# A change to a kernel

A Trainium2 kernel in raw Bass. Each change is traced through the code before it is run; then its result is given, and at the end why.

## The inputs

From the reference program:

~~~python
D_MODEL = 1024
BATCH = 1
SEQ = 256
DEPTH = 2
GRID_W = 64
CTX_LEN = 256
ROPE_THETA = 10000.0
NORM_EPS = 1e-6
SUBLN_EPS = 1e-5
LN_EPS = 1e-5
Q_BLOCK = 128
A_GROUPS = 8
A_WIDTH = D_MODEL // 2
A_GROUP_DIM = A_WIDTH // A_GROUPS
A_CHUNK = 128
B_HEADS = 4
B_HEAD_DIM = 64
B_V_DIM = 2 * B_HEAD_DIM
B_WIDTH = B_HEADS * B_V_DIM
B_QK = B_HEADS * 2 * B_HEAD_DIM
EVEN_IN = 3 * A_WIDTH + 2 * B_QK + 2 * B_WIDTH
EVEN_MIX = A_WIDTH + B_WIDTH
EVEN_SPLITS = (A_WIDTH, 2 * A_WIDTH, 3 * A_WIDTH, 3 * A_WIDTH + B_QK,
               3 * A_WIDTH + 2 * B_QK, 3 * A_WIDTH + 2 * B_QK + B_WIDTH)
C_HEADS = 8
C_NOPE = 128
C_ROPE = 64
C_V = 128
C_Q_RANK = 256
C_KV_RANK = 128
C_WIDTH = C_HEADS * C_V
ODD_IN = C_Q_RANK + C_KV_RANK + C_ROPE + C_WIDTH
ODD_SPLITS = (C_Q_RANK, C_Q_RANK + C_KV_RANK, C_Q_RANK + C_KV_RANK + C_ROPE)
N_EVEN = (DEPTH + 1) // 2
N_ODD = DEPTH // 2
F32 = jnp.float32
GLA_HEADS = 4
GLA_VW = D_MODEL // 2
GLA_DV = GLA_VW // GLA_HEADS
GLA_LORA = 16
def setup_inputs(seed=0):
    out = dict(first_inputs(seed))
    for name, value in second_inputs(seed + 1).items():
        if name != "x":
            out[name + "_2"] = value
    return out
def setup_inputs(seed=0):
    import zlib
    import numpy as np
    out = dict(_drawn_inputs(seed))
    spreads = {}
    factors = {'norm_w': 4.775,
     'ada_b': 3.534,
     'a_bs': 7.172,
     'a_ln_w': 7.886,
     'a_ln_b': 8.0,
     'b_lq1': 4.838,
     'b_lk1': 2.781,
     'b_lq2': 200.0,
     'b_lk2': 4.395,
     'b_subln_w': 6.906,
     'c_q_norm_w': 8.0,
     'c_kv_norm_w': 8.0,
     'gla_a_b_2': 4.827,
     'gla_norm_g_2': 4.761,
     'rwkv_w2_2': 8.0,
     'rwkv_a0_2': 3.099,
     'rwkv_k_k_2': 3.323,
     'rwkv_lnx_g_2': 2.803,
     'rwkv_lnx_b_2': 4.949}
    for name, (base, spread) in spreads.items():
        noise = np.random.default_rng([zlib.crc32(name.encode()), seed]).standard_normal(out[name].shape)
        drawn = base * np.exp(spread * noise) if base else spread * noise
        out[name] = __import__('jax').numpy.asarray(drawn.astype(out[name].dtype))
    for name, factor in factors.items():
        out[name] = (out[name] * factor).astype(out[name].dtype)
    return out
~~~

## The kernel

This version passes the check below. Parts that the changes do not touch are left out, as marked.

~~~python
import math
from contextlib import ExitStack, contextmanager
import numpy as np
import concourse.bass as bass
from concourse import mybir
F32 = mybir.dt.float32
F32R = mybir.dt.float32r
BF16 = mybir.dt.bfloat16
U32 = mybir.dt.uint32
ALU = mybir.AluOpType
ACT = mybir.ActivationFunctionType
AX_X = mybir.AxisListType.X
P = 128
D = 1024
KC = D // P
T = 256
TC = 512
SLOT = 2048
SLOTS = 4
WB = SLOT // KC
PARTS = 4
PART = SLOT // PARTS
BANK = 512
BANKS = 8
A_W, A_G = 512, 8
B_H, B_D, B_V = 4, 64, 128
C_H, C_N, C_R, C_V, C_Q, C_KV = 8, 128, 64, 128, 256, 128
G_H, G_K, G_V, G_LORA, G_TAU = 4, 64, 128, 16, 16.0
# ... lines 29 to 49 left out
def constants():
    i = np.arange(P)
    tiles = lambda a: np.concatenate([a[:P], a[P:]], -1)
    parts = {
        "ident": np.eye(P),
        "ones": np.ones((P, P)),
        "headones": (i[:, None] // 64 == i[None, :] // 64) * 1.0,
# ... lines 57 to 62 stand in the diff
    parts["axcos"], parts["axsin"] = tiles(ca), tiles(sa)
    c, s = rope_tables(S_D)
    parts["cosA"], parts["sinA"] = tiles(c), tiles(s)
    c, s = rope_tables(I_D)
    parts["cosI"], parts["sinI"] = tiles(c), tiles(s)
# ... lines 68 to 71 left out
    at, off = {}, 0
    for name, a in parts.items():
        at[name] = (off, a.shape[1])
        off += a.shape[1]
    return np.concatenate(list(parts.values()), 1).astype(np.float32), at
def masks():
# ... lines 78 to 80 left out
    parts = {"before": chunk & (a < b), "upto": chunk & (a <= b)}
# ... lines 82 to 87 left out
    at, off = {}, 0
    for name, x in parts.items():
        at[name] = (off, x.shape[1])
        off += x.shape[1]
    return np.concatenate(list(parts.values()), 1).astype(np.uint32), at
CONST, CONST_AT = constants()
# ... lines 94 to 104 left out
ROW_AT, _o = {}, 0
for _n, _w in ROWS:
    ROW_AT[_n] = (_o, _w)
    _o += _w
NROWS = _o
class Steps:
    def __init__(self, sem):
        self.sem, self.n = sem, 0
    def step(self, ins):
        ins.then_inc(self.sem, 1)
        self.n += 1
        return self.n
    def settle(self, eng, n=None):
        eng.wait_ge(self.sem, self.n if n is None else n)
def spread(ap, axis, n):
    a = ap.unsqueeze(axis)
    shape = list(a.shape)
    shape[axis] = n
    return a.broadcast_to(shape)
class Core:
    def __init__(self, nc, ctx, dram):
# ... lines 126 to 128 left out
        self.ident = self.sb("ident", [P, P])
        self.cols = self.sb("cols", [P, COLS2])
        self.ring = [self.sb(f"ring{s}", [P, SLOT]) for s in range(SLOTS)]
        self.bank = [ctx.enter_context(nc.psum_tensor(f"bank{b}", [P, BANK], F32)) for b in range(BANKS)]
        self.landed = [self.sem(f"weights_landed{s}") for s in range(SLOTS)]
        self.filled = self.sem("bank_filled")
        self.drained = {"act": self.sem("act_drained"), "dve": self.sem("dve_drained")}
        self.nfilled = 0
        self.hi = [self.sb(f"w_hi{i}", [P, PART], F32R) for i in range(PARTS)]
        self.lo = [self.sb(f"w_lo{i}", [P, PART], F32R) for i in range(PARTS)]
        self.hi_ready, self.lo_ready, self.consumed = self.sem("w_hi_ready"), self.sem("w_lo_ready"), self.sem("w_consumed")
        self.nparts = 0
        self.split_ahead = 0
        self.ndrained = {"act": 0, "dve": 0}
# ... lines 143 to 148 left out
        self.free_at = []
        self.fed = 0
        self.taken = 0
    def sb(self, name, shape, dt=F32):
        self.made[name] = self.made.get(name, 0) + 1
        if self.made[name] > 1:
            name = f"{name}_{self.made[name]}"
        return self.ctx.enter_context(self.nc.sbuf_tensor(name, shape, dt))
# ... lines 157 to 162 left out
    def sem(self, name):
        return self.whole.enter_context(self.nc.semaphore(name))
    def col(self, name, i=0, n=1):
        o = COL_AT[name][0] + i
        return self.cols[:, o:o + n] if o < COLS2 else self.cols1[:, o - COLS2:o - COLS2 + n]
    def feed(self, sync, count):
        end = min(len(self.plan), self.taken_before + count + SLOTS)
        while self.fed < end:
            b = self.fed
            if b >= SLOTS:
                sync.wait_ge(*self.free_at[b - SLOTS])
            src, n = self.plan[b]
# ... lines 175 to 177 left out
            sync.dma_start(dst, src).then_inc(self.landed[b % SLOTS], 16)
            self.fed += 1
    def ask_root(self, dve, x, scale, eps, src=None):
        dve.tensor_scalar(x, x if src is None else src, scale, eps, ALU.mult, ALU.add).then_inc(self.radicand, 1)
# ... lines 182 to 191 left out
    def take(self, pe):
        b = self.taken
        pe.wait_ge(self.landed[b % SLOTS], 16 * (b // SLOTS + 1))
# ... lines 195 to 198 left out
class Fills:
    def __init__(self, k, owners):
        self.k, self.owners = k, owners
        self.base = k.nfilled
        self.dbase = dict(k.ndrained)
        seen = dict(self.dbase)
        self.count = []
        for o in owners:
            seen[o] += 1
            self.count.append((o, seen[o]))
        k.ndrained.update(seen)
    def bank(self, n):
        return self.k.bank[n % BANKS]
    def wait_free(self, pe, n):
        if n >= BANKS:
            owner, count = self.count[n - BANKS]
            pe.wait_ge(self.k.drained[owner], count)
    def wait_drained(self, eng, n):
        owner, count = self.count[n]
        eng.wait_ge(self.k.drained[owner], count)
    def fill(self, ins):
        ins.then_inc(self.k.filled, 1)
        self.k.nfilled += 1
    def wait_full(self, eng, n):
        eng.wait_ge(self.k.filled, self.base + n + 1)
# ... lines 224 to 246 stand in the diff
        act.wait_ge(k.landed[b % SLOTS], 16 * (b // SLOTS + 1))
        if g >= PARTS:
            act.wait_ge(k.consumed, g - PARTS + 1)
        act.activation(k.hi[g % PARTS][:, 0:n], src, ACT.Copy).then_inc(k.hi_ready, 1)
    def low(self, eng, h):
# ... lines 252 to 254 left out
        src, n = self.source(h)
        eng.wait_ge(k.hi_ready, g + 1)
        eng.tensor_tensor(k.lo[g % PARTS][:, 0:n], src, k.hi[g % PARTS][:, 0:n].bitcast(F32), ALU.subtract).then_inc(k.lo_ready, 1)
    def parts(self, pe, h):
        k, g, w = self.k, self.h0 + h, self.widths[h // PARTS]
        pe.wait_ge(k.hi_ready, g + 1)
        pe.wait_ge(k.lo_ready, g + 1)
# ... lines 262 to 265 left out
    def wait_done(self, eng, h):
        eng.wait_ge(self.k.consumed, self.h0 + h + 1)
class Ahead:
    def __init__(self, k):
        self.split = Split(k, [k.plan[k.taken][1] // KC], ahead=True)
        k.split_ahead = PARTS
    def high(self, act):
        for h in range(PARTS):
            self.split.high(act, h)
# ... lines 275 to 287 stand in the diff
                seen[owner(b, i)] += 1
            counts.append(dict(seen))
        k.ndrained.update(seen)
        if beside:
            beside.begin(counts, loaded, 16 * len(loads))
        @block.tensor
        def _(pe):
            if norm:
                norm.tensor(pe)
            for b in range(n):
# ... lines 298 to 303 stand in the diff
                    w = split.parts(pe, PARTS * b + part)
                    if norm and b == 0:
                        norm.wait_chunk(pe, KC // PARTS * (part + 1) - 1)
                    for i, (kind, arg) in enumerate(outs(b)):
# ... lines 308 to 322 left out
        def program(name, eng):
            act, low = name == "act", name == low_on
            if norm and act:
                norm.squares(eng)
            for b in range(-1, n):
                for h in range(PARTS * (b + 1), PARTS * (b + 2)):
                    if h < PARTS * n and act:
                        split.high(eng, h)
                    if h < PARTS * n and low:
                        split.low(eng, h)
                if norm and b == -1 and name != "pool":
                    (norm.scalar if act else norm.vector)(eng)
                if b >= 0 and name != "pool":
                    for i in range(len(outs(b))):
# ... lines 337 to 342 stand in the diff
        def _(act):
            program("act", act)
        @block.vector
# ... lines 346 to 348 left out
        def _(pool):
            program("pool", pool)
        @block.sync
# ... lines 352 to 358 stand in the diff
    if kind == "act":
        return eng.activation(dst, src, func)
    return eng.tensor_copy(dst, src)
def plan_columns(k, w, c0, c1):
    for c in range(c0, c1, WB):
        n = min(WB, c1 - c)
        k.plan.append((w.rearrange("(k p) n -> p k n", p=P)[:, :, c:c + n], KC * n))
def setup(k):
    nc, d = k.nc, k.d
    k.h = k.sb("residual", [P, KC, TC])
    k.ones = k.sb("ones", [P, P])
    k.cols1 = k.sb("cols1", [P, NCOLS - COLS2])
    loaded = k.sem("setup_loaded")
    with nc.Block() as block:
# ... lines 373 to 379 left out
        def _(act):
            o = CONST_AT["ident"][0]
            act.dma_start(k.ident[:, :], d["const"][:, o:o + P]).then_inc(loaded, 16)
            o = CONST_AT["ones"][0]
            act.dma_start(k.ones[:, :], d["const"][:, o:o + P]).then_inc(loaded, 16)
# ... lines 385 to 398 stand in the diff
            @block.scalar
            def _(act):
                k.act.step(act.activation(cond[:, :, :].rearrange("p k c -> p (k c)"), k.col("cond", 0, 16), ACT.Silu))
                k.act.settle(act)
                act.activation(parts[:, :, 0:2], cond[:, :, :], ACT.Copy).then_inc(ready, 1)
                for h in range(PARTS * n):
# ... lines 405 to 411 stand in the diff
                pe.wait_ge(ready, 2)
                for b in range(n):
                    if 2 <= b < KC + 2:
                        rms.sum(pe, b - 2)
                    if b >= MOD_BANKS:
                        pe.wait_ge(k.drained["dve"], k.ndrained["dve"] + b - MOD_BANKS + 1)
                    for part in range(PARTS):
                        hi, lo = split.parts(pe, PARTS * b + part)
                        for c in range(KC // PARTS):
                            cc = KC // PARTS * part + c
                            pe.matmul(k.bank[b % MOD_BANKS][0:4, 0:WB], parts[:, cc, :], hi[:, c, :], start=(cc == 0), stop=False,
                                      skip_group_check=True)
# ... lines 424 to 438 stand in the diff
                    if b < n:
                        for part in range(PARTS):
# ... lines 441 to 465 stand in the diff
        self.squared, self.summed, self.scaled, self.rounded, self.ready = (
            k.sem(f"{s}_{layer}") for s in ("squared", "summed", "scaled", "rounded", "normed"))
        self.rstd = rstd[:, 0:tokens]
    def square(self, act, c):
        act.activation(self.work[:, c, 0:self.tokens], self.k.h[:, c, 0:self.tokens], ACT.Square).then_inc(self.squared, 1)
    def sum(self, pe, c):
        pe.wait_ge(self.squared, c + 1)
        mm = pe.matmul(self.k.bank[7][:, 0:self.tokens], self.k.ones[:, :], self.work[:, c, 0:self.tokens], start=(c == 0), stop=(c == KC - 1))
        if c == KC - 1:
            mm.then_inc(self.summed, 1)
    def stats(self, dve):
        k = self.k
        dve.wait_ge(self.summed, 1)
        k.ask_root(dve, self.rstd, 1.0 / D, 1e-6, k.bank[7][:, 0:self.tokens])
# ... lines 480 to 486 stand in the diff
            k.root(act, self.rstd)
        done = []
        for c in range(KC + 1):
            if c < KC:
# ... lines 491 to 494 left out
                else:
                    for s in range(self.tokens // T):
                        o = self.work[:, c, s * T:s * T + T]
                        k.act.step(act.activation(o, o, ACT.Identity, bias=k.mod[:, self.layer, c, s:s + 1],
                                                  scale=k.mod[:, self.layer, 8 + c, s:s + 1]))
                done.append(k.act.n)
            if c >= 1:
                k.act.settle(act, done[c - 1])
                act.activation(self.out[0][:, c - 1, 0:self.tokens], self.work[:, c - 1, 0:self.tokens], ACT.Copy).then_inc(self.rounded, 1)
    def vector(self, dve):
        k, n = self.k, self.tokens
# ... lines 506 to 511 stand in the diff
            if c >= 2:
                dve.wait_ge(self.rounded, c - 1)
                dve.tensor_tensor(lo[:, c - 2, 0:n], self.work[:, c - 2, 0:n], hi[:, c - 2, 0:n].bitcast(F32), ALU.subtract).then_inc(self.ready, 1)
    def wait_chunk(self, pe, c):
        pe.wait_ge(self.ready, c + 1)
def alone(k, norm):
    with k.nc.Block() as block:
        k.begin()
        ahead = Ahead(k)
# ... lines 521 to 537 left out
class EarlySquares:
    def __init__(self, k, rms, name):
        self.k, self.rms = k, rms
        n = rms.tokens
        self.sq, self.acc = k.sb(f"sq_{name}", [P, 2, n]), k.sb(f"sq_acc_{name}", [P, n])
        self.squared, self.added = k.sem(f"chunks_squared_{name}"), k.sem(f"squares_added_{name}")
    def begin(self, counts, loaded, n_loaded):
        self.steps = self.k.dve.n
        self.drained = [c["dve"] for c in counts]
    def tensor(self, pe, b):
        if b < KC // 2:
            return
        k, bank = self.k, self.k.bank[7][:, 0:self.rms.tokens]
        pe.wait_ge(self.added, KC - 3)
        pe.matmul(bank, k.ones[:, :], self.acc[:, :], start=True, stop=False)
        for j in range(2):
            pe.wait_ge(self.squared, KC - 1 + j)
            mm = pe.matmul(bank, k.ones[:, :], self.sq[:, j, :], start=False, stop=j == 1)
        mm.then_inc(self.rms.summed, 1)
    def scalar(self, act, b):
        k, n = self.k, self.rms.tokens
        act.wait_ge(k.dve.sem, self.steps + n // T * (b + 1))
        act.wait_ge(k.drained["dve"], self.drained[b])
        if b:
            act.wait_ge(self.added, 2 * b - 1)
        for j in range(2):
            act.activation(self.sq[:, j, :], k.h[:, 2 * b + j, 0:n], ACT.Square).then_inc(self.squared, 1)
    def vector(self, dve, b):
        if b == KC // 2 - 1:
            return
        dve.wait_ge(self.squared, 2 * b + 2)
        if b == 0:
            dve.tensor_tensor(self.acc[:, :], self.sq[:, 0, :], self.sq[:, 1, :], ALU.add).then_inc(self.added, 1)
        else:
            for j in range(2):
                dve.wait_ge(self.added, 2 * b - 1 + j)
                dve.tensor_tensor(self.acc[:, :], self.acc[:, :], self.sq[:, j, :], ALU.add).then_inc(self.added, 1)
    def gpsimd(self, pool, b):
        pass
class Totals:
    def __init__(self, k, name):
        self.k = k
        self.acc = k.small_f32[:, KC * T:(KC + 2) * T].rearrange("p (c t) -> p c t", c=2)
        self.summed, self.added = k.sem(f"ln_totals_{name}"), k.sem(f"pairs_added_{name}")
    def begin(self, counts, loaded, n_loaded):
        self.counts = counts
    def tensor(self, pe, b):
        if b < KC // 2:
            return
        k = self.k
        pe.wait_ge(self.added, 2)
        for j in range(2):
            pe.matmul(k.bank[6][:, 0:T], k.ones[:, :], self.acc[:, j, :], start=j == 0, stop=False)
        pe.wait_ge(k.drained["dve"], self.counts[b - 1]["dve"])
        for j in range(2):
            mm = pe.matmul(k.bank[6][:, 0:T], k.ones[:, :], k.y[:, KC - 2 + j, :], start=False, stop=j == 1)
        mm.then_inc(self.summed, 1)
    def scalar(self, act, b):
        pass
    def vector(self, dve, b):
        k, y = self.k, self.k.y
        if b < KC // 2 - 1:
            at = slice(2 * b + 2, 2 * b + 4)
            k.dve.step(dve.tensor_tensor(y[:, at, :], k.xh[:, at, :].bitcast(F32), k.xl[:, at, :].bitcast(F32), ALU.add))
        if b in (1, 2):
            dve.wait_ge(k.drained["dve"], self.counts[b]["dve"])
            if b == 2:
                dve.wait_ge(self.added, 1)
            dve.tensor_tensor(self.acc, y[:, 0:2, :] if b == 1 else self.acc, y[:, 2 * b:2 * b + 2, :], ALU.add).then_inc(self.added, 1)
    def gpsimd(self, pool, b):
        pass
def project_out(k, src, tokens, update, name, beside):
    per = 2 if tokens == T else 1
    outs = [("feature", [(0, P), (P, 2 * P)])] if per == 2 else [("feature", [(0, P)]), ("feature", [(P, 2 * P)])]
    project(k, src, tokens, [WB] * (D // WB), lambda b: outs,
            lambda kind, eng, b, i, bank: update(eng, 2 * b + i, bank), lambda b, i: "dve", beside=beside)
def to_feature_major(k, jobs, name, project_next=False):
# ... lines 615 to 617 left out
    with nc.Block() as block:
        k.begin()
        ahead = Ahead(k) if project_next else None
        fills = Fills(k, ["dve" if pairs else ("act", "dve")[n % 2] for n in range(len(jobs))])
        def views(n):
            dst = jobs[n][1][0] if pairs else jobs[n][1]
            src = fills.bank(n)[0:dst.shape[0], 0:len(jobs[n][0]) * P]
# ... lines 625 to 634 left out
        def _(act):
            if ahead:
                ahead.high(act)
            for n in range(0, len(jobs), 1 if pairs else 2):
                fills.wait_full(act, n)
                if pairs:
                    act.activation(jobs[n][1][0], views(n), ACT.Copy).then_inc(highs, 1)
                else:
                    fills.drain(n, act.activation(jobs[n][1], views(n), ACT.Copy))
        @block.vector
        def _(dve):
            for n in range(0 if pairs else 1, len(jobs), 1 if pairs else 2):
                fills.wait_full(dve, n)
                if pairs:
                    dve.wait_ge(highs, n + 1)
                    fills.drain(n, dve.tensor_tensor(jobs[n][1][1], views(n), jobs[n][1][0].bitcast(F32), ALU.subtract))
# ... lines 651 to 659 left out
def rope_axial(eng, k, x, cos, sin, heads, tmp, S=None):
    S = S or k.pool
# ... lines 662 to 666 left out
    for s in range(2):
        for e in range(2):
            S.step(eng.tensor_tensor(t4[:, :, s, e, :], x4[:, :, s, 1 - e, :], spread(s4[:, s, e, :], 1, heads), ALU.mult))
    S.settle(eng)
    x3, t3 = x.rearrange("p (h d) -> p h d", h=heads), tmp.rearrange("p (h d) -> p h d", h=heads)
# ... lines 672 to 684 stand in the diff
        self.rms = rms
        self.k, self.proj, self.wsT, self.row, self.const, self.mix, self.lam = k, proj, wsT, row, const, mix, lam
        self.tmp = mix[:, 0, A_W:2 * A_W]
        self.vn = mix[:, 1:3, A_W:2 * A_W]
        self.lprod = mix[:, 3, A_W:A_W + 2 * B_D]
        self.stats = k.sb("stats", [P, 4, 6])
        self.mean = k.sb("mean", [P, 4, 2])
        self.rstd = k.sb("rstd", [P, 4])
        self.lsum = k.sb("lsum", [P, 2])
        self.normed, self.mixed, self.gated, self.lams = (k.sem(n) for n in ("v_normed", "v_mixed", "gated", "lambda_sums"))
    def begin(self, counts, loaded, n_loaded):
        self.counts, self.loaded, self.n_loaded = counts, loaded, n_loaded
# ... lines 697 to 710 left out
    def scalar(self, act, b):
        if b == 4:
            act.wait_ge(self.lams, 1)
            act.activation(self.lsum[:, :], self.lsum[:, :], ACT.Exp).then_inc(self.lams, 1)
            self.k.root(act, self.rstd[:, :])
    def gpsimd(self, pool, b):
        if b < 10:
            return
        k = self.k
        m, c0 = (b - 10) // 2, (3 * A_W, 4 * A_W)[b % 2]
        pool.wait_ge(self.loaded, self.n_loaded)
        pool.wait_ge(k.drained["dve"], self.counts[9]["dve"])
        cos, sin = self.const("axcos")[:, m * B_D:m * B_D + B_D], self.const("axsin")[:, m * B_D:m * B_D + B_D]
        rope_axial(pool, k, self.proj[:, m, c0:c0 + 512], cos, sin, 2 * B_H, self.tmp)
        k.pool.settle(pool)
    def norm(self, dve, m):
        S, x = self.k.dve, self.vn[:, m % 2, :]
# ... lines 728 to 733 left out
        dve.tensor_tensor(x, x, self.row("a_ln_b"), ALU.add).then_inc(self.normed, 1)
    def gate(self, dve, m):
        S, out = self.k.dve, self.mix[:, m, 0:A_W]
# ... lines 737 to 748 left out
    def vector(self, dve, b):
        k, S = self.k, self.k.dve
        if b == 4:
            dve.wait_ge(self.loaded, self.n_loaded)
            dve.wait_ge(self.rms.ready, KC)
# ... lines 754 to 756 left out
            dve.wait_ge(k.drained["act"], self.counts[3]["act"])
# ... lines 758 to 781 left out
def diff_attention(k, proj, qT, kT, row, nlam, mix):
# ... lines 783 to 794 left out
    combined, turned, turned_out = k.sem("combined"), k.sem("turned"), k.sem("turned_out")
    mixed, squared, finished = k.sem("attended"), k.sem("out_squared"), k.sem("finished")
    keys = lambda m: (0, TC) if m < 2 else (T, TC)
    with nc.Block() as block:
# ... lines 799 to 839 left out
        def _(act):
            for u in range(n_units + 4):
                if u < n_units:
# ... lines 843 to 846 left out
                    for j in range(2):
                        act.activation(prob[:, u % 3, j, 0:b - a], k.bank[4 * (u % 2) + j][:, 0:b - a], ACT.Exp,
                                       bias=mx[:, u % 3, j:j + 1], scale=B_D ** -0.5,
# ... lines 850 to 913 left out
def attention(k, units, n_keys, scores_of, value_of, scale, bias_of, store, name):
# ... lines 915 to 922 left out
    normed, turned, turned_out = k.sem(f"normed_{name}"), k.sem(f"turned_{name}"), k.sem(f"turned_out_{name}")
    mixed, stored = k.sem(f"attended_{name}"), k.sem(f"stored_{name}")
    bank = lambda u: k.bank[(0, 1, 6, 7)[u % 4]][:, 0:n_keys]
    with nc.Block() as block:
        k.begin()
        ahead = Ahead(k)
# ... lines 929 to 971 left out
        def _(dve):
            S = k.dve
            for u in range(N + 4):
                if u < N:
# ... lines 976 to 979 left out
                    if bias_of is not None:
# ... lines 981 to 985 left out
                        src = prob[:, u % 3, :]
# ... lines 987 to 1006 left out
def odd_project(k, xn, cq, ckv, zT, norm):
    def outs(b):
# ... lines 1009 to 1011 left out
    def store(name, eng, b, i, bank):
# ... lines 1013 to 1055 left out
def odd_queries(k, cqT, ckvT, qnT, qr, knT, v):
    nc = k.nc
    with nc.Block() as block:
# ... lines 1059 to 1105 left out
        def _(act):
            for n in range(0, len(jobs), 2):
                dst, src = piece(n)
                fills.wait_full(act, n)
                fills.drain(n, act.activation(dst, src, ACT.Copy))
        @block.vector
        def _(dve):
            for n in range(1, len(jobs), 2):
                dst, src = piece(n)
                fills.wait_full(dve, n)
                fills.drain(n, dve.tensor_copy(dst, src))
# ... lines 1117 to 1136 left out
def load(k, name, pairs):
    nc = k.nc
    loaded = k.sem(f"loaded_{name}")
    with nc.Block() as block:
# ... lines 1141 to 1145 left out
        def _(act):
            for dst, src in pairs:
                act.dma_start(dst, src).then_inc(loaded, 16)
            act.wait_ge(loaded, 16 * len(pairs))
def first_block(k):
    nc, d = k.nc, k.d
    h = k.h
    def residual(layer):
        def update(dve, n, bank):
            for s in range(2):
                c, o, which = (n, h[:, n, s * T:s * T + T], s) if layer == 0 else (n + s, h[:, n + s, 0:T], 0)
                ins = dve.scalar_tensor_tensor(out=o, in0=bank[:, s * T:s * T + T], scalar=k.mod[:, layer, 16 + c, which:which + 1],
                                               in1=o, op0=ALU.mult, op1=ALU.add)
                if s == 0:
                    k.dve.step(ins)
# ... lines 1161 to 1176 stand in the diff
            modulation(k, rms)
            with k.room():
                proj = k.sb("proj", [P, 4, 7 * A_W])
# ... lines 1180 to 1186 stand in the diff
                for c0, dst in ((3 * A_W, qT), (4 * A_W, kT)):
                    for m in range(4):
                        jobs.append(([proj[:, m, c0 + P * f:c0 + P * f + P] for f in range(4)], dst[:, :, m * P:m * P + P]))
                to_feature_major(k, jobs, "even_qk")
# ... lines 1191 to 1196 left out
            rms = RmsNorm(k, 1, TC, rstd, "sums")
            project_out(k, mixT, TC, residual(0), "even", EarlySquares(k, rms, "even"))
        with k.room():
# ... lines 1200 to 1202 left out
            with k.room():
                xn = k.sb("xn1_hi", [P, KC, TC], F32R), k.sb("xn1_lo", [P, KC, TC], F32R)
# ... lines 1205 to 1230 left out
            def store(dve, unit, bank):
# ... lines 1232 to 1243 left out
            rms = RmsNorm(k, None, T, rstd, "sums", (k.xh, k.xl))
# ... lines 1245 to 1249 left out
class LayerNorm:
    def __init__(self, k, g, b, name, work, totalled):
        self.k, self.g, self.b, self.totalled = k, g, b, totalled
        self.y = k.y
        self.work, self.mean, self.rstd = work[:, 0:KC, :], work[:, KC, :], work[:, KC + 1, :]
        if not k.norms:
            k.ln_sems = [k.sem(s) for s in ("ln_summed", "ln_centred", "ln_squared", "ln_scaled", "ln_rounded", "ln_ready")]
        self.summed, self.centred, self.squared, self.scaled, self.rounded, self.ready = k.ln_sems
        self.before, self.chunks = k.norms, KC * k.norms
        k.norms += 1
    def tensor(self, pe):
        k = self.k
        for c in range(KC):
            pe.wait_ge(self.squared, self.chunks + c + 1)
            mm = pe.matmul(k.bank[7][:, 0:T], k.ones[:, :], self.work[:, c, :], start=(c == 0), stop=(c == KC - 1))
        mm.then_inc(self.summed, 1)
# ... lines 1266 to 1289 left out
        k, S = self.k, self.k.dve
# ... lines 1291 to 1315 left out
def recurrent_project(k, b, loads, beside):
    whole = [("feature", [(0, P), (P, 2 * P)])]
    kinds = {"lora": [("feature", [(64, 160), (0, 64)])], "gal": [("feature", [(0, G_LORA)])], "raw": whole, "gq": whole, "gk": whole,
             "gv": [("token", 0), ("token", 1)], "gg": [("token", 0), ("token", 1)]}
    def store(kind, eng, blk, i, bank):
        name = RECURRENT[blk][0]
        both = bank[:, :].rearrange("p (a t) -> p a t", a=2)
# ... lines 1323 to 1332 left out
    project(k, (k.xh, k.xl), T, [n for _, n in RECURRENT], lambda blk: kinds[RECURRENT[blk][0]], store,
            lambda blk, i: "dve" if blk < 2 else "act", loads=loads, beside=beside)
class Preparation:
    def __init__(self, k, b, const):
        self.k, self.b, self.const = k, b, const
        self.shifted, self.lora, self.low, self.gates, self.logs, self.scans, self.cums, self.exps, self.norm_sq, self.norm_sum = (
            k.sem(n) for n in ("lora_shifted", "lora_ready", "low_rank_done", "gates_ready", "gla_logs", "gla_scans", "decay_sums",
                               "exps", "kk_squared", "kk_summed"))
    def begin(self, counts, loaded, n_loaded):
        self.counts, self.loaded, self.n_loaded = counts, loaded, n_loaded
# ... lines 1343 to 1405 left out
    def gpsimd(self, pool, blk):
        pass
    def shift(self, dve, c0, c1):
        k, S, x, d = self.k, self.k.dve, self.b["raw"], self.b["shift"]
# ... lines 1410 to 1417 left out
        k, b, S, const = self.k, self.b, self.k.dve, self.const
# ... lines 1419 to 1497 left out
            S.step(dve.scalar_tensor_tensor(out=A(b["at"]), in0=A(kk), scalar=-1.0, in1=A(b["la"]), op0=ALU.mult, op1=ALU.mult))
# ... lines 1499 to 1511 left out
    kinds = [("XT", "bt", "at", "joinT1", 8), ("LT", "bt", "at", "before", 8), ("X", "at", "bt", "join1", 8),
             ("MakT", "kt", "at", "before", 8), ("MrbT", "bt", "rt", "upto", 8), ("MrkT", "kt", "rt", "upto", 8),
             ("AT", "gki", "gqi", "upto", 4)]
# ... lines 1515 to 1559 left out
    for _ in levels:
# ... lines 1561 to 1613 left out
    outs, outs_out = k.sem("chunk_outputs"), k.sem("chunk_outputs_drained")
    rows = lambda h: slice(64 * (h % 2), 64 * (h % 2) + 64)
# ... lines 1616 to 1701 left out
                S.step(dve.tensor_tensor(b["S"][:, :, :], b["S"][:, :, :], spread(b["gdec"][:, :, last], 2, P), ALU.mult))
                S.settle(dve)
                dve.wait_ge(s3, 2 * c + 1)
                dve.tensor_tensor(b["S"][:, :, :], b["S"][:, :, :], k.bank[5][:, 0:2 * P].rearrange("p (f e) -> p f e", f=2),
                                  ALU.add).then_inc(s3_out, 1)
# ... lines 1707 to 1777 left out
        y, xh, xl = k.y[:, n:n + 2, :], k.xh[:, n:n + 2, :].bitcast(F32), k.xl[:, n:n + 2, :].bitcast(F32)
# ... lines 1779 to 1799 left out
        const = lambda name: cpart[:, P + 2:P + 2 + T]
# ... lines 1801 to 1804 left out
        mix = k.sb("mix2", [P, 2, D])
# ... lines 1806 to 1891 left out
    def __init__(self, k, b, const, norm, work):
        self.k, self.b, self.const, self.norm = k, b, const, norm
        flat = work.rearrange("p c t -> p (c t)")
        self.relu = flat[:, 0:6 * T].rearrange("p (n m t) -> p n m t", n=3, m=2)
        self.tmp, self.tmp_pool = flat[:, 6 * T:8 * T], flat[:, 8 * T:10 * T]
        self.best = k.sb("best8", [P, 2, 8])
        self.rotated, self.turned, self.turned_out, self.scored, self.rectified, self.used, self.q_pool, self.q_dve, self.q_turned = (
            k.sem(n) for n in ("index_rotated", "index_turned", "index_turned_out", "index_scored", "rectified", "relu_used",
                               "q_rotated_pool", "q_rotated_dve", "q_turned"))
    def begin(self, counts, loaded, n_loaded):
        self.counts, self.loaded, self.n_loaded = counts, loaded, n_loaded
    def bank(self, n):
        return self.k.bank[(2, 6, 7, 3)[n % 4]]
# ... lines 1905 to 1949 left out
        src = bank[:, 0:cols]
# ... lines 1951 to 1977 left out
    def gpsimd(self, pool, blk):
        if blk != 6:
            return
        b, const = self.b, self.const
        pool.wait_ge(self.loaded, self.n_loaded)
        pool.wait_ge(self.norm.ready, self.norm.chunks + KC)
        pool.wait_ge(self.k.drained["act"], self.counts[4]["act"])
        rotate_halves(pool, self.k.pool, b["q"][:, :, 0:WB], 2, const("cosA"), const("sinA"), self.tmp_pool, self.q_pool)
# ... lines 1986 to 1998 left out
        S, const, best = self.k.dve, self.const, self.best
        score, bias = self.b["score"], self.b["bias"]
# ... lines 2001 to 2005 left out
        for _ in range(TOPK // 8):
# ... lines 2007 to 2019 left out
        k, b, const, S = self.k, self.b, self.const, self.k.dve
# ... lines 2021 to 2090 left out
STEPS = ROUND * PAIR
POOL_ROUNDS = 5
HALF_J = P_N // 2
GROUP = 4
# ... lines 2095 to 2104 left out
class Peer:
    def __init__(self, k, layer, hidden, qT, keys, iota):
        self.k, self.layer, self.hidden, self.qT, self.keys = k, layer, hidden, qT, keys
# ... lines 2108 to 2125 left out
        at = 0
# ... lines 2127 to 2151 left out
        self.b0, self.h0 = k.taken, k.nparts
# ... lines 2153 to 2158 left out
        slot = (self.b0 + s) % SLOTS
# ... lines 2160 to 2165 left out
        slot = (self.b0 + s) % SLOTS
# ... lines 2167 to 2316 left out
        k, S = self.k, self.k.dve
# ... lines 2318 to 2366 left out
        S, gate = self.k.dve, self.gate
# ... lines 2368 to 2374 left out
        k, S = self.k, self.k.dve
# ... lines 2376 to 2389 left out
        at = bass.ds(r * (STEPS * GROUP) + n * GROUP, GROUP)
# ... lines 2391 to 2428 left out
    def vector(self, dve):
# ... lines 2430 to 2468 left out
        for q in range(KC // 2):
            at = slice(2 * q, 2 * q + 2)
# ... lines 2471 to 2473 left out
        for q in range(KC // 2):
            at = slice(2 * q, 2 * q + 2)
            dve.scalar_tensor_tensor(out=y[:, at, :], in0=y[:, at, :], scalar=DN_ALPHA,
                                     in1=k.bank[q][:, :].rearrange("p (c t) -> p c t", c=2), op0=ALU.mult, op1=ALU.add).then_inc(self.updated, 1)
    def gpsimd(self, pool):
        with pool.Fori(0, POOL_ROUNDS) as r:
            for s in range(ROUND):
                for q in range(PARTS):
                    self.low(pool, r, s, q)
        pool.wait_ge(self.applied, 2 * HALF_J)
        pool.memset(self.k.ones, 1.0).then_inc(self.ones_ready, 1)
    def load_slot(self, sync, side, r, s, j):
        k = self.k
        slot = (self.b0 + s) % SLOTS
# ... lines 2488 to 2506 left out
        norm = LayerNorm(k, ("mix_g", 8 * layer), ("mix_b", 8 * layer), f"mix{layer}", view(HALF_J, KC + 2), totalled)
# ... lines 2508 to 2533 left out
    for c0, c1 in recurrent_columns():
# ... lines 2535 to 2538 left out
    for c0, c1 in ((kw, end), (qi, kw), (kv, qi), (q, kv)):
# ... lines 2540 to 2542 left out
def second_block(k, out):
# ... lines 2544 to 2547 left out
    k.ones = k.small_f32[:, SMALL // 2 - P:SMALL // 2]
# ... lines 2549 to 2552 left out
    norm = LayerNorm(k, ("ffn_g", 8), ("ffn_b", 8), "ffn1", k.sb("ln_work", [P, KC + 2, T]), totalled)
    stored = k.sem("out_stored")
    with nc.Block() as block:
# ... lines 2556 to 2567 left out
        def _(sync):
            for c in range(0, KC, 2):
                sync.wait_ge(norm.rounded, norm.chunks + c + 2)
                sync.dma_start(out.rearrange("(k p) t -> p k t", p=P)[:, c:c + 2, :], norm.work[:, c:c + 2, :]).then_inc(stored, 16)
# ... lines 2572 to 2580 stand in the diff
    plan_columns(k, d["odd_w_in"], C_Q + C_KV + C_R, C_Q + C_KV + C_R + D)
    for g in range(2):
        k.plan.append((d["c_wq_b"].rearrange("(k p) n -> p k n", p=P)[:, :, 768 * g:768 * g + 768], 2 * 768))
    k.plan.append((d["c_wkv_b"], SLOT))
# ... lines 2585 to 2591 left out
        k.xh, k.xl = k.sb("x_hi", [P, KC, T], F32R), k.sb("x_lo", [P, KC, T], F32R)
# ... lines 2593 to 2637 left out
~~~

## The check

Each version is built for the chip and then run in the instruction-level simulator with its race detector on. The run must end, and the outputs must be finite and agree with the reference within bounds. A version can fail by a data race, a semaphore race, a deadlock, NaN or inf, wrong values, a read of memory that it has not written, or a refusal by the build. The simulator fills memory that was never written with NaN and refuses most reads of bytes that still belong to an earlier tile. The race detector takes semaphore waits and drains, with what follows from them, as order. Queue order serves between TensorE's matmuls and transposes, except in the row-tile case below; on another engine it does not order a compute instruction's write after an earlier compute instruction's read, whatever the distance. It also counts as data races, when nothing orders them, two engines on one PSUM bank and 32-partition quadrant, reads included; two matmuls from different row tiles of one tiling mode into one bank and quadrant; and two Pool instructions in which different Q7 cores both read or both write the same 16 partitions, the cores being counted from each operand's start partition. A wait on an engine's compute instruction covers its earlier compute instructions. Most reads of SBUF or PSUM bytes last written under another tensor's name are refused, padding included.

## Change 1, to the kernel above

~~~diff
--- before.py
+++ after.py
@@ -57,6 +57,7 @@
         "iota": np.tile(i, (P, 1)) * 1.0,
         "iota16": np.tile(np.arange(16), (P, 1)) * 1.0,
         "headsel": (i[:, None] // 64 == np.arange(2)[None, :]) * 1.0,
+        "modsel": ((i[:, None] % 32 // 4 == np.arange(16)[None, :] // 2) & (i[:, None] % 2 == np.arange(16)[None, :] % 2)) * 1.0,
         "within": np.tile((np.arange(T) % CH != 0) * 1.0, (P, 1)),
     }
     ca, sa = axial_tables()
@@ -224,23 +225,30 @@
     def drain(self, n, ins):
         ins.then_inc(self.k.drained[self.owners[n]], 1)
 class Split:
-    def __init__(self, k, widths, ahead=False):
+    def __init__(self, k, widths, ahead=False, between=None):
         self.k, self.widths = k, widths
-        self.b0, self.h0 = k.taken, k.nparts
+        self.h0 = k.nparts
+        self.slots = [k.taken + b for b in range(len(widths))]
         self.done_before = 0
         if ahead:
             return
-        k.taken += len(widths)
         k.nparts += PARTS * len(widths)
-        k.free_at += [(k.lo_ready, self.h0 + PARTS * (b + 1)) for b in range(len(widths))]
+        freed = [(k.lo_ready, self.h0 + PARTS * (b + 1)) for b in range(len(widths))]
+        if between:
+            self.slots = [k.taken + b for b in between.blocks]
+            between.split, between.slots = self, [k.taken + b for b in between.own]
+            order = sorted(zip(between.blocks + between.own, freed + between.freed()))
+            freed = [at for _, at in order]
+        k.taken += len(freed)
+        k.free_at += freed
         self.done_before = k.split_ahead
         k.split_ahead = 0
     def source(self, h):
-        b = self.b0 + h // PARTS
+        b = self.slots[h // PARTS]
         n = self.widths[h // PARTS] * KC // PARTS
         return self.k.ring[b % SLOTS][:, (h % PARTS) * n:(h % PARTS) * n + n], n
     def high(self, act, h):
-        k, b, g = self.k, self.b0 + h // PARTS, self.h0 + h
+        k, b, g = self.k, self.slots[h // PARTS], self.h0 + h
         if h < self.done_before:
             return
         src, n = self.source(h)
@@ -275,13 +283,13 @@
     def low(self, pool):
         for h in range(PARTS):
             self.split.low(pool, h)
-def project(k, x, tokens, widths, outs, store, owner, low_on="pool", norm=None, loads=(), beside=None):
+def project(k, x, tokens, widths, outs, store, owner, low_on="pool", norm=None, loads=(), beside=None, between=None):
     nc = k.nc
     n = len(widths)
     loaded = k.sem(f"loaded{k.taken}") if loads else None
     with nc.Block() as block:
         k.begin()
-        split = Split(k, widths)
+        split = Split(k, widths, between=between)
         counts, seen = [], dict(k.ndrained)
         for b in range(n):
             for i in range(len(outs(b))):
@@ -298,6 +306,8 @@
                 if b >= 2:
                     for name in ("act", "dve"):
                         pe.wait_ge(k.drained[name], counts[b - 2][name])
+                if between:
+                    between.tensor(pe, b)
                 if beside:
                     beside.tensor(pe, b)
                 for part in range(PARTS):
@@ -337,6 +347,8 @@
                         if owner(b, i) == name:
                             split.wait_done(eng, PARTS * b + PARTS - 1)
                             store(name, eng, b, i, k.bank[4 * (b % 2) + i]).then_inc(k.drained[name], 1)
+                if between and b >= 0:
+                    {"act": between.scalar, "dve": between.vector, "pool": between.gpsimd}[name](eng, b)
                 if beside and b >= 0:
                     {"act": beside.scalar, "dve": beside.vector, "pool": beside.gpsimd}[name](eng, b)
         @block.scalar
@@ -352,7 +364,7 @@
         def _(sync):
             for dst, src in loads:
                 sync.dma_start(dst, src).then_inc(loaded, 16)
-            k.feed(sync, n)
+            k.feed(sync, n + (len(between.own) if between else 0))
             if loads:
                 sync.wait_ge(loaded, 16 * len(loads))
 def copy(kind, eng, dst, src, func=ACT.Copy):
@@ -385,14 +397,18 @@
             act.dma_start(k.h[:, :, 0:T], d["xT"].rearrange("(k p) t -> p k t", p=P)).then_inc(loaded, 16)
             act.dma_start(k.h[:, :, T:TC], d["ctxT"].rearrange("(k p) t -> p k t", p=P)).then_inc(loaded, 16)
             act.wait_ge(loaded, 96)
+def weigh_scale(k, dve, layer):
+    scale = k.mod[:, layer, 8:16, :]
+    k.dve.step(dve.scalar_tensor_tensor(out=scale, in0=scale, scalar=1.0, in1=spread(k.col("norm_w", 8 * layer, 8), 2, 2),
+                                        op0=ALU.add, op1=ALU.mult))
 def modulation(k, rms):
     nc = k.nc
-    n = 24
+    n = 12
+    parts = k.padded[:, :, 28:32]
     with k.room():
         cond = k.sb("silu_cond", [P, KC, 2])
-        parts = k.sb("cond_parts", [P, KC, 4], F32R)
         rowed = k.sb("mod_rows", [4, n, WB])
-        ready, turned = k.sem("cond_ready"), k.sem("mod_turned")
+        ready, turned = k.sem("cond_ready"), k.mod_turned
         with nc.Block() as block:
             k.begin()
             split = Split(k, [WB] * n)
@@ -405,7 +421,7 @@
                     split.high(act, h)
                     if h % PARTS == PARTS - 1 and 1 <= h // PARTS <= KC:
                         rms.square(act, h // PARTS - 1)
-                    if h == PARTS * (KC + 4) - 1:
+                    if h == PARTS * (KC + 3) - 1:
                         k.root(act, rms.rstd)
             @block.tensor
             def _(pe):
@@ -424,15 +440,16 @@
                             mm = pe.matmul(k.bank[b % MOD_BANKS][0:2, 0:WB], parts[:, cc, 0:2], lo[:, c, :], start=False,
                                            stop=(cc == KC - 1), skip_group_check=True)
                         split.done(mm)
-                for layer in range(2):
-                    pe.wait_ge(k.drained["dve"], k.ndrained["dve"] + 12 * (layer + 1))
-                    for f in range(24):
-                        mm = pe.transpose(k.bank[layer][:, 4 * f:4 * f + 4], rowed[:, 12 * layer + f // 2, (f % 2) * P:(f % 2) * P + P],
-                                          k.ident[0:4, 0:4])
-                    mm.then_inc(turned, 1)
+                pe.wait_ge(k.drained["dve"], k.ndrained["dve"] + n)
+                for f in range(24):
+                    mm = pe.transpose(k.bank[0][:, 4 * f:4 * f + 4], rowed[:, f // 2, (f % 2) * P:(f % 2) * P + P], k.ident[0:4, 0:4])
+                mm.then_inc(turned, 1)
             @block.vector
             def _(dve):
                 S = k.dve
+                for c0 in (0, PADDED // 2 + 2):
+                    S.step(dve.tensor_scalar(k.padded[:, :, c0:c0 + 28], spread(k.ones[:, 0:28], 1, KC), 0.0, None, ALU.mult))
+                S.settle(dve)
                 dve.wait_ge(ready, 1)
                 dve.tensor_tensor(parts[:, :, 2:4], cond[:, :, :], parts[:, :, 0:2].bitcast(F32), ALU.subtract).then_inc(ready, 1)
                 for b in range(n + 1):
@@ -441,25 +458,76 @@
                             split.low(dve, PARTS * b + part)
                     if b >= 1:
                         split.wait_done(dve, PARTS * b - 1)
-                        if b == KC + 3:
+                        if b == KC + 2:
                             rms.stats(dve)
                         dve.tensor_copy(rowed[:, b - 1, :], k.bank[(b - 1) % MOD_BANKS][0:4, 0:WB]).then_inc(k.drained["dve"], 1)
-                for layer in range(2):
-                    dve.wait_ge(turned, layer + 1)
-                    bank = k.bank[layer][:, 0:96].rearrange("p (f q c) -> p f q c", q=2, c=2)
-                    mod = k.mod[:, layer, :, :]
-                    S.step(dve.tensor_tensor(mod, bank[:, :, 0, :], spread(k.col("ada_b", 24 * layer, 24), 2, 2), ALU.add))
-                    S.settle(dve)
-                    S.step(dve.tensor_tensor(mod, mod, bank[:, :, 1, :], ALU.add))
-                    S.settle(dve)
-                    scale = k.mod[:, layer, 8:16, :]
-                    S.step(dve.scalar_tensor_tensor(out=scale, in0=scale, scalar=1.0, in1=spread(k.col("norm_w", 8 * layer, 8), 2, 2),
-                                                    op0=ALU.add, op1=ALU.mult))
+                dve.wait_ge(turned, 1)
+                bank = k.bank[0][:, 0:96].rearrange("p (f q c) -> p f q c", q=2, c=2)
+                mod = k.mod[:, 0, :, :]
+                S.step(dve.tensor_tensor(mod, bank[:, :, 0, :], spread(k.col("ada_b", 0, 24), 2, 2), ALU.add))
+                S.settle(dve)
+                S.step(dve.tensor_tensor(mod, mod, bank[:, :, 1, :], ALU.add))
+                S.settle(dve)
+                weigh_scale(k, dve, 0)
             @block.sync
             def _(sync):
                 k.feed(sync, n)
         k.ndrained["dve"] += n
 MOD_BANKS = BANKS - 1
+PADDED = 60
+class Deferred:
+    COUNT = 12
+    def __init__(self, k):
+        self.k = k
+        self.blocks = [0, 1] + [2 * b - 1 for b in range(2, self.COUNT + 2)]
+        self.own = [2 * j + 2 for j in range(self.COUNT)]
+        self.hi, self.lo = k.xh, k.xl
+        self.high, self.low, self.summed, self.kept = (k.sem(n) for n in ("ada_high", "ada_low", "ada_summed", "ada_kept"))
+    def freed(self):
+        return [(self.low, j + 1) for j in range(self.COUNT)]
+    def source(self, j):
+        return self.k.ring[self.slots[j] % SLOTS][:, :].rearrange("p (k n) -> p k n", k=KC)
+    def bank(self, j):
+        return self.k.bank[4 * (j % 2) + 3][0:32, WB:2 * WB]
+    def tensor(self, pe, b):
+        j = b - 2
+        if not 0 <= j < self.COUNT:
+            return
+        k = self.k
+        pe.wait_ge(self.low, j + 1)
+        if j >= 2:
+            pe.wait_ge(self.kept, j - 1)
+        at = 28 - 4 * (j % 8)
+        for c in range(KC):
+            for q, w in enumerate((self.hi, self.lo)):
+                mm = pe.matmul(self.bank(j), k.padded[:, c, at:at + 32], w[:, c, :], start=c == 0 and q == 0, stop=c == KC - 1 and q == 1)
+        mm.then_inc(self.summed, 1)
+    def scalar(self, act, b):
+        if b >= self.COUNT:
+            return
+        k, slot = self.k, self.slots[b]
+        act.wait_ge(k.landed[slot % SLOTS], 16 * (slot // SLOTS + 1))
+        if b:
+            act.wait_ge(self.summed, b)
+        act.activation(self.hi[:, :, :], self.source(b), ACT.Copy).then_inc(self.high, 1)
+    def vector(self, dve, b):
+        j = b - 2
+        if 0 <= j < self.COUNT:
+            self.split.wait_done(dve, PARTS * b + PARTS - 1)
+            rows = self.k.mod_rows[0:32, j // 8, :]
+            if j % 8 == 0:
+                dve.tensor_copy(rows, self.bank(j)).then_inc(self.kept, 1)
+            else:
+                dve.wait_ge(self.kept, j)
+                dve.tensor_tensor(rows, rows, self.bank(j), ALU.add).then_inc(self.kept, 1)
+        if b >= self.COUNT:
+            return
+        dve.wait_ge(self.high, b + 1)
+        if b:
+            dve.wait_ge(self.summed, b)
+        dve.tensor_tensor(self.lo[:, :, :], self.source(b), self.hi[:, :, :].bitcast(F32), ALU.subtract).then_inc(self.low, 1)
+    def gpsimd(self, pool, b):
+        pass
 class RmsNorm:
     def __init__(self, k, layer, tokens, rstd, early, out=None, work=None):
         self.k, self.layer, self.tokens, self.out, self.work, self.early = k, layer, tokens, out, work, early
@@ -480,7 +548,27 @@
     def squares(self, act):
         pass
     def tensor(self, pe):
-        pass
+        if self.layer != 1:
+            return
+        k = self.k
+        for s in range(2):
+            for q in range(2):
+                mm = pe.matmul(k.bank[4][:, 16 * (2 * s + q):16 * (2 * s + q) + 16], k.mod_rows[0:32, s, q * P:q * P + P], k.modsel[0:32, :],
+                               start=True, stop=True)
+        mm.then_inc(k.mod_turned, 1)
+    def modulate(self, dve):
+        k, S = self.k, self.k.dve
+        mod = k.mod[:, 1, :, :]
+        dve.wait_ge(k.mod_turned, 2)
+        bias = spread(k.col("ada_b", 24, 24), 2, 2)
+        for s, n in ((0, 16), (1, 8)):
+            by_half = lambda x: x.rearrange("p (j q) c -> p j q c", q=2)
+            src = k.bank[4][:, 32 * s:32 * s + 32].rearrange("p (q j c) -> p j q c", q=2, c=2)[:, 0:n // 2, :, :]
+            f = slice(16 * s, 16 * s + n)
+            S.step(dve.tensor_tensor(by_half(mod[:, f, :]), src, by_half(bias[:, f, :]), ALU.add))
+        S.settle(dve)
+        weigh_scale(k, dve, 1)
+        S.settle(dve)
     def scalar(self, act):
         k = self.k
         if self.early == "sums":
@@ -506,6 +594,8 @@
         hi, lo = self.out
         if self.early == "sums":
             self.stats(dve)
+        if self.layer == 1:
+            self.modulate(dve)
         for c in range(KC + 2):
             if c < KC:
                 dve.tensor_tensor(self.work[:, c, 0:n], k.h[:, c, 0:n], self.rstd, ALU.mult).then_inc(self.scaled, 1)
@@ -672,13 +762,13 @@
     S.step(eng.tensor_tensor(x3, x3, spread(cos, 1, heads), ALU.mult))
     S.settle(eng)
     S.step(eng.tensor_tensor(x3, x3, t3, ALU.add))
-def even_project(k, xn, proj, norm, beside, loads):
+def even_project(k, xn, proj, norm, beside, loads, between):
     kinds = ["gelu"] * 4 + ["silu"] * 2 + ["copy"] * 6 + ["silu"] * 2
     def store(name, eng, b, i, bank):
         func = {"gelu": ACT.Gelu, "silu": ACT.Silu, "copy": ACT.Copy}[kinds[b]]
         return copy(name, eng, proj[:, i, b * WB:b * WB + WB], bank[:, 0:WB], func)
     project(k, xn, TC, [WB] * 14, lambda b: [("token", m) for m in range(TC // P)], store,
-            lambda b, i: "dve" if kinds[b] == "copy" else "act", norm=norm, beside=beside, loads=loads)
+            lambda b, i: "dve" if kinds[b] == "copy" else "act", norm=norm, beside=beside, loads=loads, between=between)
 SPATIAL_AT = 7
 class SpatialGating:
     def __init__(self, k, proj, wsT, row, const, mix, lam, rms):
@@ -1161,16 +1251,21 @@
             return ins
         return update
     with k.room():
-        rows = k.sb("rows", [P, NROWS])
+        rows = k.sb("rows", [P, ROW_AT["gla_g"][0]])
         consts = k.sb("consts", [P, 2 * 128])
         wsT = k.sb("wsT", [P, A_G, P])
         row = lambda name, n=None: rows[:, ROW_AT[name][0]:ROW_AT[name][0] + (n or ROW_AT[name][1])]
         const = lambda name: consts[:, 0:128] if name == "axcos" else consts[:, 128:256]
         o = CONST_AT["axcos"][0]
-        loads = [(rows[:, :], d["rows"].partition_broadcast(P)), (consts[:, :], d["const"][:, o:o + 256]), (wsT[:, :, :], d["a_wsT"])]
+        loads = [(rows[:, :], d["rows"][0:ROW_AT["gla_g"][0]].partition_broadcast(P)), (consts[:, :], d["const"][:, o:o + 256]), (wsT[:, :, :], d["a_wsT"])]
         nlam = k.sb("nlam", [P, 16])[:, 0:1]
         rstd = k.sb("rms_rstd", [P, TC])
         k.mod = k.sb("mod", [P, 2, 24, 2])
+        k.mod_rows = k.sb("mod_rows1", [P, 2, WB])
+        k.mod_turned = k.sem("mod_turned")
+        k.padded = k.sb("cond_parts", [P, KC, PADDED], F32R)
+        k.modsel = k.sb("modsel", [P, 16])
+        loads.append((k.modsel[:, :], d["const"][:, CONST_AT["modsel"][0]:CONST_AT["modsel"][0] + 16]))
         with k.room():
             mix = k.sb("mix", [P, 4, D])
             rms = RmsNorm(k, 0, TC, rstd, "stats", work=mix.rearrange("p m n -> p (m n)").rearrange("p (c t) -> p c t", c=KC))
@@ -1180,7 +1275,7 @@
                 with k.room():
                     xn = k.sb("xn_hi", [P, KC, TC], F32R), k.sb("xn_lo", [P, KC, TC], F32R)
                     rms.out = xn
-                    even_project(k, xn, proj, rms, SpatialGating(k, proj, wsT, row, const, mix, nlam, rms), loads)
+                    even_project(k, xn, proj, rms, SpatialGating(k, proj, wsT, row, const, mix, nlam, rms), loads, Deferred(k))
                 qT = k.sb("qT", [P, B_H, TC])
                 kT = k.sb("kT", [P, B_H, TC])
                 jobs = []
@@ -2572,9 +2667,12 @@
             sync.wait_ge(stored, 16 * (KC // 2))
 def plan_weights(k):
     d = k.d
-    for layer in range(2):
-        plan_columns(k, d["ada_w"][layer], 0, 3 * D)
-    plan_columns(k, d["even_w_in"], 0, 7 * A_W)
+    plan_columns(k, d["ada_w"][0], 0, 3 * D)
+    plan_columns(k, d["even_w_in"], 0, WB)
+    for b in range(1, 14):
+        plan_columns(k, d["even_w_in"], WB * b, WB * b + WB)
+        if b <= Deferred.COUNT:
+            plan_columns(k, d["ada_w"][1], WB * b - WB, WB * b)
     plan_columns(k, d["even_w_out"], 0, D)
     plan_columns(k, d["odd_w_in"], 0, C_Q)
     plan_columns(k, d["odd_w_in"], C_Q, C_Q + C_KV + C_R)
~~~

### Trace

1. The diff, in order.
- `constants`: a new `modsel` of 16 columns.
- `Split`: `between` interleaves foreign ring blocks; `slots` replaces `b0`; `free_at` is merged by sorted position.
- `project`: `between` called in the tensor, act, dve and pool programs; `feed` counts its blocks.
- `modulation`: 12 blocks (layer 0 only), stats and root one block earlier, condition parts in `k.padded`, one transposed bank.
- `Deferred`: 12 layer 1 blocks; `k.xh`/`k.xl`, columns 256:512 of banks 3 and 7 in partitions 0:32, four semaphores, `mod_rows`.
- `RmsNorm`: layer 1 gets four matmuls into bank 4 and `modulate`.
- `even_project`, `first_block`, `plan_weights`: plumbing, buffers, shorter `rows`, interleaved plan.

2. Does the plan agree with the slots? `plan_weights` appends even 0, even 1, ada 0, even 2, ada 1, up to even 12, ada 11, even 13. `blocks` is 0, 1, 3, 5, ..., 25 and `own` is 2, 4, ..., 24. Even 2 is at 3 and ada 0 at 2; even 13 is at 25 and ada 11 at 24. There are 26 entries, matching `feed(sync, n + 12)`. The sort keys are unique, so each release stays with its block. This closes.

3. Can the ring lock up? Ada b sits at 2b+2 and reuses the slot of 2b-2, which is ada b-2, released by `(self.low, b-1)`. DVE makes that low at its iteration b-2. Even b+1 at 2b+1 reuses even b-1, released by its `lo_ready`. ACT at iteration b first does the highs of even b+1, then its stores, then waits `self.summed` at b. That sum is made by PE at block b+1, which needs low b (DVE iteration b-1) and the drains of block b-1. For b=1: PE block 2 needs low 1 from DVE iteration 0, which needs high 1 from ACT iteration 0. For b=11: PE block 12 needs low 11 from DVE iteration 10. `kept` at j-1 is reached by DVE iteration j. No cycle appears in the printed lines.

4. Is `padded` filled and placed right? DVE zeroes columns 0:28 and 32:60 by `tensor_scalar(..., 0.0, None, ALU.mult)` from loaded ones; ACT writes 28:30 and DVE 30:32. With `at = 28 - 4 * (j % 8)`, j=0 takes 28:60, placing the parts in output rows 0:4; j=7 takes 0:32, rows 28:32; j=11 takes 16:48, rows 12:16. The other rows are zero. The first copy of each half fills all 32 rows, so later adds read written data. `modsel` picks rows 4j+c and 4j+2+c for column 2j+c, which is the high plus low condition. Arithmetic closes.

5. `modulation` timing: the sums of chunks 0..7 run at PE blocks 2..9, so `stats` at DVE b=10 has its data. ACT runs `k.root` after `h == 43`, the last part of block 10; DVE does the lows of block 10 before `stats`, and needs only highs 40..43. It closes. `mod_turned` is 1 here and 2 after the later matmuls in `RmsNorm.tensor`, matching `wait_ge(k.mod_turned, 2)`.

6. Are `hi` and `lo` protected? ACT rewrites `hi` for ada b after `summed` b, when PE has read ada b-1; PE had waited `low`, so DVE's read of `hi` is covered too. DVE rewrites `lo` after the same `summed`. Each is [P, 8, 256], matching the ring view. `k.xh` is also passed to a later `RmsNorm` in `first_block`; its allocation is printed in the main function. The lines between it and the call are left out.

7. Accumulation in the shared bank. Deferred j goes to bank `4 * (j % 2) + 3`; at PE block b=j+2 this is `4 * (b % 2) + 3`, the bank in which the block's token output i=3 uses columns 0:256. The Trainium skill's PSUM page says a starting matmul clears the written bits of the whole bank over its quadrants, not the data. The deferred group closes before the block's own group starts, since `between.tensor` precedes the parts loop and matmuls run in order. No group is open when the other starts, so the values stand.

8. Who reads that bank after PE? Block b's output i=3 is drained by `store(name, eng, b, i, k.bank[4 * (b % 2) + i])`, over all 128 partitions, by ACT for kinds gelu and silu (b = 0..5, 12, 13) and by DVE for copy (b = 6..11). Deferred rows are read in `between.vector` by DVE: `self.split.wait_done(dve, PARTS * b + PARTS - 1)` and then `dve.tensor_copy(rows, self.bank(j))` or the add.

Question: at b=2, are the ACT read and the DVE read of bank 3 ordered? ACT runs, for i=3, `split.wait_done(act, 11)` and a Gelu activation out of `bank[3][:, 0:256]`, partitions 0:128. DVE owns no store at b=2, so it goes to `between.vector(dve, 2)`: j=0, `wait_done(dve, 11)`, then `tensor_copy` out of `bank[3][0:32, 256:512]`. Both wait for the same `consumed` count and nothing more. Quadrant 0 of bank 3 is common to both.

9. Could another wait order them? For DVE to follow ACT it would need `drained["act"]` up to `counts[2]` or a later ACT increment. Its preceding waits in `between.vector(dve, 1)` are `high` at 2, made by ACT in iteration 1 before its iteration 2 stores, and `summed` at 1, made by PE. The `beside` wait on `counts[3]["act"]` stands under `b == 4` and runs after `between.vector(dve, 4)`; it also covers only blocks through 3, not ACT's block 4 read. For ACT to follow DVE it would need `kept` or a later DVE increment; ACT waits on `summed` only, and only after its stores. PE waits on `kept`, but first for j=2, at block 4. So no wait orders the pair at b=2.

10. The same pattern returns: b=3 on bank 7 with j=1, b=4 on bank 3 with j=2, b=5 on bank 7, then b=12 and 13 with j=10 and 11. At b=6..11 both readers are DVE and no conflict arises. The disjoint columns do not help: the PSUM page says ScalarE and VectorE reads of one bank and quadrant collide even on different columns, and return wrong data.

11. The remaining places. PE reuse of bank 3 at block b+2 waits for `drained` of both engines and for `kept` j-1, so both readers are covered there. `modulate` reads bank 4 after `mod_turned`; PE's chunks of the next projection wait for `ready`, which DVE raises later. `S.settle` precedes the `scaled` increments, and `mod` is thus finished before ACT uses it. New buffers cost 2048 + 1920 + 64 bytes per partition before any padding, while `rows` and the former `cond_parts` give some back; the full total cannot be formed from the printed lines. DMA for `modsel` is in `loads`, awaited by `project`.

12. Weighing: the plan, ring, padding and sums hold as far as the lines show. The ACT store and the DVE read of bank 3, quadrant 0, at block 2 are unordered on every schedule, and the detector counts two reads on one bank and quadrant. This is the first fault met; a PSUM bank data race is forecast, before any output comparison.

Verdict before the run: it fails with a data race (chance of passing: 4 in 100).

### Result

The version failed with a data race.

~~~text
PsumBankConflict: PSUM bank conflict (core 0): Activation READ(bank3) and the earlier DVE READ(bank3) both use PSUM bank 3, partitions 0-31, and nothing orders them: the earlier instruction is DVE instruction #87 and engine Activation is only synchronized with DVE instructions through #85.
Prior Instruction I-2840 : DVE TensorCopy wait:S[w_consumed]>=60 out=[dt.float32@mod_rows1_set:[[512, 32], [1, 256]]] in=[dt.float32@bank3_set+256:[[512, 32], [1, 256]]]  update:S[ada_kept]++1
Current Instruction I-2613 : ACT Activation wait:S[w_consumed]>=60 out=[dt.float32@proj_set+11264:[[14336, 128], [1, 256]]] in=[dt.float32@bank3_set:[[512, 128], [1, 256]], 0, 1, 0] func=ActivationFunctionType.Gelu  update:S[act_drained]++1
~~~

## Trying a fix

Steps 8 to 10 found this: both instructions wait only for `w_consumed` >= 60, the end of block 2, then DVE #87 and the ACT Gelu read bank 3, partitions 0-31. DVE needs the wait on ACT's drain count at every deferred read, bank 7 included.

~~~diff
--- before.py
+++ after.py
@@ -297,4 +297,6 @@
             counts.append(dict(seen))
         k.ndrained.update(seen)
+        if between:
+            between.counts = counts
         if beside:
             beside.begin(counts, loaded, 16 * len(loads))
@@ -515,4 +517,5 @@
         if 0 <= j < self.COUNT:
             self.split.wait_done(dve, PARTS * b + PARTS - 1)
+            dve.wait_ge(self.k.drained["act"], self.counts[b]["act"])
             rows = self.k.mod_rows[0:32, j // 8, :]
             if j % 8 == 0:
~~~

The wait puts each deferred read after ACT's stores through the same block; PE's `kept` wait covers the bank's next use. ACT stores block b before `between.scalar(act, b)`, so no printed wait returns to the blocked DVE, and for blocks 6 to 11 the count is already reached. The left-out bank use of `SpatialGating` and the space total remain possible second faults. Chance of passing: 77 in 100.

The patched version passed the check.

The run confirms that the wait on `k.drained["act"]` orders the two readers; the patched version was not run on a chip. The patch cures the fault and gives up ACT and DVE reading the shared bank side by side in blocks 2 to 5, 12 and 13. "DVE needs the wait ... at every deferred read" is too wide: in blocks 6 to 11 DVE does both drains itself. No printed line shows another place to mend.

## Why change 1 failed

The rule is in the check's own statement and in the message: two engines on one PSUM bank and 32-partition quadrant, reads included, need an order between them. Before the change, the printed lines drained each projection bank by the one engine that `owner(b, i)` names, and PE's wait on `drained` covered the reuse.

A chip would be harmed where the two reads overlap: the Trainium skill's PSUM page measures ScalarE and VectorE reads of one bank and quadrant, disjoint columns included, as raising `PSUM_COLLISION`, with mostly wrong data.

The trace in hindsight. Steps 8 and 9 decided it. Three slips, none bearing on the fault. Step 3 says "the slot of 2b-2, which is ada b-2"; for b = 1 that slot is position 0, even 0, and for b = 0 it is the slot of the last modulation block but one; both are released by `lo_ready`. Step 3 also says "Even b+1 at 2b+1 reuses even b-1"; for b = 0 and b = 1, even 1 at position 1 and even 2 at position 3 reuse slots of modulation blocks, the latter that of the last one; these too are released by `lo_ready`. Step 9 says "ACT waits on `summed` only"; `Deferred.scalar` also waits on `landed`, and `split.high` on `landed` and `consumed`. None of these waits that ACT makes before its block 2 store follows the DVE read at block 2. The patched version, which keeps the rest, settles the doubts of steps 2 to 7 and 11 for the simulator, the left-out lines of step 6 included.

To carry over. When work for a second engine is tucked into spare columns of a PSUM bank that another engine drains, check that some wait orders the two drains by bank and quadrant; a shared wait on PE does not, and disjoint columns do not help.
